# A change to a kernel

A Trainium2 kernel in raw Bass. Each change is traced through the code before it is run; then its result is given, and at the end why.

## The inputs

From the reference program:

~~~python
D_MODEL = 1024
BATCH = 1
SEQ = 512
DEPTH = 1
D_HEAD = 64
NSA_HEADS = 8
NSA_KV_HEADS = 2
NSA_GROUP = NSA_HEADS // NSA_KV_HEADS
D_NSA = NSA_HEADS * D_HEAD
D_KV = NSA_KV_HEADS * D_HEAD
N_BRANCH = 3
N_GATES = NSA_HEADS * N_BRANCH
CMP_BLOCK = 32
CMP_STRIDE = 16
CMP_HIDDEN = 256
SEL_BLOCK = 64
SEL_TOPK = 16
WINDOW = 512
Q_BLOCK = 64
GMLP_GROUPS = 8
GMLP_GROUP_DIM = 64
D_GMLP = GMLP_GROUPS * GMLP_GROUP_DIM
CHUNK = 128
D_MIX = D_NSA + D_GMLP
D_PROJ = D_NSA + 6 * D_KV + N_GATES + 2 * D_GMLP
SPLITS = (D_NSA, D_NSA + D_KV, D_NSA + 2 * D_KV, D_NSA + 3 * D_KV, D_NSA + 4 * D_KV, D_NSA + 5 * D_KV, D_NSA + 6 * D_KV, D_NSA + 6 * D_KV + N_GATES)
REL_BUCKETS = 32
REL_MAX_DIST = 128
D_FF = 2816
CONV_WIDTH = 3
EPS = 1e-6
NEG_INF = -1e30
FORCED_SCORE = 1e4
_first_inputs = first_inputs
_narrow_inputs = first_inputs
DEPTH_2 = 2
CHUNK_2 = 64
Q_BLOCK_2 = 128
ROPE_THETA = 10000.0
RMS_EPS = 1e-6
A_HEADS = D_MODEL // 128
A_HEAD_DIM = 64
IDX_HEADS = 8
def setup_inputs(seed=0):
    out = dict(first_inputs(seed))
    for name, value in second_inputs(seed + 1).items():
        if name != "x":
            out[name + "_2"] = value
    for name, value in third_inputs(seed + 2).items():
        if name != "x":
            out[name + "_3"] = value
    return out
def setup_inputs(seed=0):
    import zlib
    import numpy as np
    out = dict(_drawn_inputs(seed))
    spreads = {}
    factors = {'cmp_b1_k': 3.767, 'k_norm_cmp': 2.838}
    for name, (base, spread) in spreads.items():
        noise = np.random.default_rng([zlib.crc32(name.encode()), seed]).standard_normal(out[name].shape)
        drawn = base * np.exp(spread * noise) if base else spread * noise
        out[name] = jnp.asarray(drawn.astype(out[name].dtype))
    for name, factor in factors.items():
        out[name] = (out[name] * factor).astype(out[name].dtype)
    return out
~~~

## The kernel

This version passes the check below. Parts that the changes do not touch are left out, as marked.

~~~python
import math
from contextlib import ExitStack, contextmanager
import numpy as np
import concourse.bass as bass
from concourse import mybir
from concourse.alu_op_type import AluOpType as ALU
F32 = mybir.dt.float32
ACT = mybir.ActivationFunctionType
AX_X = mybir.AxisListType.X
P = 128
T = 512
TT = T // P
# ... lines 13 to 26 left out
RING_AT = H_AT + 2 * KD * T
# ... lines 28 to 30 left out
WORK_AT = CONST_AT + CONST_WORDS
# ... lines 32 to 45 left out
        self.psum = nc.alloc_psum_tensor("psum", [P, BANKS, BANK], F32)
# ... lines 47 to 95 left out
    def __init__(self, engine, sem, base=0):
        self.engine, self.sem, self.base, self.n = engine, sem, base, 0
# ... lines 98 to 107 left out
    engine.nop(nofuse=True)
def pairs(n):
    return n // 2, n % 2
def norm_stage(core, ones, gain, out=None, following=None):
# ... lines 112 to 118 left out
    with stage(nc, *UNIT_SEMS, "squared_act", "squared_dve", "summed", "warm", "mean_ready", "root_ready",
               "inverted", "normed", "rounded", "rests", starts=UNIT_STARTS) as (block, *sems):
        squared_act, squared_dve, summed, warm, mean_ready, root_ready, inverted, normed, rounded, rests = sems[8:]
        def rest(engine, k):
            engine.wait_ge(rounded, k + 1)
            engine.tensor_tensor(core.h_lo[:, k, :], whole[:, k, :], core.h_hi[:, k, :].bitcast(F32),
                                 ALU.subtract).then_inc(rests, 1)
# ... lines 126 to 129 left out
        def _(act):
# ... lines 131 to 136 left out
            for k in range(KD if out is None else 0):
                act.wait_ge(normed, k + 1)
                nc.scalar.activation(core.h_hi[:, k, :], whole[:, k, :], ACT.Copy).then_inc(rounded, 1)
# ... lines 140 to 172 left out
def round_unit(core, act, sems, c, half, per, a=1, n=UNIT):
# ... lines 174 to 176 left out
    hi = core.w_hi[:, half, :].rearrange("p (a b) -> p a b", a=a)[:, :, 0:n]
    core.nc.scalar.activation(hi, core.raw(half, a)[:, :, 0:n], ACT.Copy).then_inc(rounded[half], 1)
def rest_unit(core, dve, sems, c, half, a=1, n=UNIT):
    rounded, split = sems[2:4], sems[4:6]
    dve.wait_ge(rounded[half], c + 1)
    hi, lo = (w[:, half, :].rearrange("p (a b) -> p a b", a=a)[:, :, 0:n] for w in (core.w_hi, core.w_lo))
    core.nc.vector.tensor_tensor(lo, core.raw(half, a)[:, :, 0:n], hi.bitcast(F32), ALU.subtract
                                 ).then_inc(split[half], 1)
def load_following(core, sp, sems, following, done):
    for half, (a, src) in enumerate(following or ()):
        load_unit(core, sp, sems, done[half], half, a, src)
    for half in range(2 if following else 0):
# ... lines 189 to 191 left out
        a, src = following[0]
# ... lines 193 to 195 left out
        a, src = following[0]
# ... lines 197 to 205 left out
        starts.update(loaded0=16, loaded1=16)
    if prepared == SPLIT:
        starts.update(rounded0=1, split0=2)
# ... lines 209 to 216 left out
def walk(engine, n, visit, ahead=None, first=None):
# ... lines 218 to 233 left out
    nc.tensor.matmul(bank, l_hi, r_hi, start=start, stop=False)
    nc.tensor.matmul(bank, l_hi, r_lo, start=False, stop=False)
    return nc.tensor.matmul(bank, l_lo, r_hi, start=False, stop=stop)
def seen(core, half, a, k, lo, hi):
    b = UNIT // a
    return [w[:, half, k * b + lo:k * b + hi] for w in (core.w_hi, core.w_lo)]
def project(core, weight, cols, dst, func, conv=None, to_tokens=False, prepared=0, following=None):
# ... lines 241 to 331 left out
def rows_product(core, src, tiles, weight, finish, prepared=0, following=None, loads=(), add=None):
    nc = core.nc
    units = tiles // 2
# ... lines 335 to 338 left out
    with stage(nc, *UNIT_SEMS, "source_rounded", "banks_full", "finished", "extra_in", "added",
# ... lines 340 to 378 left out
        def _(act):
            def split(c, j):
                for half in halves(c):
                    hold(act, used[half], c + 1)
                    nc.scalar.activation(core.s_hi[:, half, :, :], src[:, bass.ds(4 * c + 2 * half, 2), :],
                                         ACT.Copy).then_inc(source_rounded, 1)
# ... lines 385 to 390 left out
        def _(dve):
            def split(c, j):
                for half in halves(c):
                    dve.wait_ge(source_rounded, 2 * c + half + 1)
                    source_rest = nc.vector.tensor_tensor(
                        core.s_lo[:, half, :, :], src[:, bass.ds(4 * c + 2 * half, 2), :],
                        core.s_hi[:, half, :, :].bitcast(F32), ALU.subtract)
# ... lines 398 to 412 left out
DH = 64
LAYERS_2 = 2
A_HEADS, IDX_HEADS, IDX_DIM, B_HEADS = 8, 8, 32, 4
# ... lines 416 to 429 left out
CT = CHUNK_COLS // P
class Ring:
    SEMS = ("loaded0", "loaded1", "rounded0", "rounded1", "split0", "split1", "used0", "used1")
    STARTS = {"split0": 1, "split1": 1, "used0": 1, "used1": 1}
    def __init__(self, core, sems, ready=0, turn=0):
        self.core = core
        self.loaded, self.rounded, self.split, self.used = sems[0:2], sems[2:4], sems[4:6], sems[6:8]
        self.units, self.uses, self.turn, self.ready = [0, 0], [0, 0], turn, ready
    def take(self, counts, uses):
        return Units(self, counts, uses)
class Units:
    def __init__(self, ring, counts, uses):
        self.ring, self.core = ring, ring.core
# ... lines 443 to 446 left out
        for half, s in enumerate(self.slots):
# ... lines 448 to 454 left out
    def round(self, act, c, half, per, a=1, n=UNIT):
# ... lines 456 to 458 left out
        hi = self.core.w_hi[:, s, :].rearrange("p (a b) -> p a b", a=a)[:, :, 0:n]
        self.core.nc.scalar.activation(hi, self.core.raw(s, a)[:, :, 0:n], ACT.Copy).then_inc(r.rounded[s], 1)
    def rest(self, dve, c, half, a=1, n=UNIT):
        s, r = self.slots[half], self.ring
        dve.wait_ge(r.rounded[s], self.at[half] + c + 1)
        hi, lo = (w[:, s, :].rearrange("p (a b) -> p a b", a=a)[:, :, 0:n] for w in (self.core.w_hi, self.core.w_lo))
        self.core.nc.vector.tensor_tensor(lo, self.core.raw(s, a)[:, :, 0:n], hi.bitcast(F32), ALU.subtract
# ... lines 466 to 473 left out
    def seen(self, half, a, k, lo, hi):
        return seen(self.core, self.slots[half], a, k, lo, hi)
    def used(self, ins, half):
        ins.then_inc(self.ring.used[self.slots[half]], 1)
class Rows:
    SEMS = ("source_rounded",)
    FIRST = (4, 5, 6, 7, 0, 1, 2, 3)
    def __init__(self, ring, src, tiles, weight, sems, source_ready=None, banks_free=None):
        self.core, self.src, self.weight = ring.core, src, weight
# ... lines 483 to 486 left out
        self.units = ring.take(counts, [counts[h] + (KD - 1 if h == last else 0) for h in range(2)])
# ... lines 488 to 506 left out
        core, units = self.core, self.units
# ... lines 508 to 521 left out
    def split_source(self, act, c, half):
# ... lines 523 to 527 left out
        self.core.nc.scalar.activation(self.core.s_hi[:, s, :, :], self.src[:, bass.ds(4 * c + 2 * half, 2), :], ACT.Copy
                                       ).then_inc(self.source_rounded, 1)
    def source_rest(self, dve, c, half):
        s = self.units.slots[half]
        dve.wait_ge(self.source_rounded, 2 * c + half + 1)
        return self.core.nc.vector.tensor_tensor(
            self.core.s_lo[:, s, :, :], self.src[:, bass.ds(4 * c + 2 * half, 2), :],
            self.core.s_hi[:, s, :, :].bitcast(F32), ALU.subtract)
# ... lines 536 to 562 left out
        c, half = self.last
        self.units.wait_used(engine, half, c + m + 1)
class Norm:
    SEMS = ("residual", "gained", "rested", "squared", "summed", "sum_ready", "mean_ready", "root_ready", "inverted")
    def __init__(self, core, ones, rows, gain, by_token, sems):
        self.core, self.ones, self.rows, self.gain, self.by_token = core, ones, rows, gain, by_token is not None
# ... lines 569 to 577 left out
    def gain_up(self, act, k):
        act.wait_ge(self.residual, k + 1)
        self.core.nc.scalar.activation(self.core.h_hi[:, k, :], self.core.x[:, k, :], ACT.Copy,
                                       scale=self.gain[:, k:k + 1]).then_inc(self.gained, 1)
    def rest(self, dve, k):
        dve.wait_ge(self.gained, k + 1)
        self.core.nc.vector.scalar_tensor_tensor(
            out=self.core.h_lo[:, k, :], in0=self.core.x[:, k, :], scalar=self.gain[:, k:k + 1],
            in1=self.core.h_hi[:, k, :].bitcast(F32), op0=ALU.mult, op1=ALU.subtract).then_inc(self.rested, 1)
# ... lines 587 to 637 left out
class Gated:
    SEMS = ("scaled", "silus", "made", "biased", "convolved", "conv_steps")
    STARTS = {"made": CT + 1}
    def __init__(self, ring, norm, gate_w, up_w, hidden, conv, sems):
        self.core, self.norm, self.weights, self.hidden = ring.core, norm, (gate_w, up_w), hidden
        self.taps, self.width, self.bias = conv if conv else (None, 0, None)
        self.conv = conv
        self.units = ring.take((FF_CHUNKS,) * 2, (CT * FF_CHUNKS,) * 2)
# ... lines 646 to 655 left out
        core = self.core
# ... lines 657 to 659 left out
        norm, units = self.norm, self.units
# ... lines 661 to 708 left out
        nc, scratch, width, units = self.core.nc, self.scratch, self.width, self.units
# ... lines 710 to 746 left out
        units, norm = self.units, self.norm
# ... lines 748 to 761 left out
        units, norm = self.units, self.norm
# ... lines 763 to 787 left out
class Tokens:
    SEMS = ("stored",)
    def __init__(self, ring, norm, weight, dst, sems):
        self.core, self.norm, self.weight, self.dst = ring.core, norm, weight, dst
        n = len(CHUNKS_2)
        self.units = ring.take((n, n), (n, 4 * n))
# ... lines 794 to 802 left out
        core, n = self.core, CHUNKS_2[c][1]
# ... lines 804 to 807 left out
        norm, units = self.norm, self.units
# ... lines 809 to 845 left out
    def store(self, act, c, m):
# ... lines 847 to 850 left out
        to, bank = self.dst[:, m, at:at + n], self.bank(c, m)
# ... lines 852 to 855 left out
        self.core.nc.scalar.activation(to, bank, ACT.Copy, scale=self.norm.stat[:, m:m + 1]).then_inc(self.stored, 1)
# ... lines 857 to 882 left out
class Select:
    SEMS = ("flipped", "rounded", "rested", "doubled", "dotted", "relued", "weighed", "scaled", "masked", "picked", "dve_steps", "pool_steps")
    STARTS = {"picked": 3}
# ... lines 886 to 890 left out
    def __init__(self, core, picker, pr, stored, rope, chunk_mask, ident, sems):
        self.core, self.picker, self.pr, self.stored, self.rope = core, picker, pr, stored, rope
        self.chunk_mask, self.ident = chunk_mask, ident
        (self.flipped, self.rounded, self.rested, self.doubled, self.dotted, self.relued, self.weighed, self.scaled, self.masked, self.picked,
# ... lines 895 to 904 left out
    def parts(self, n):
        hi, twice, lo = (self.qT[IDX_DIM * r:IDX_DIM * (r + 1), n, :] for r in range(3))
        return (hi, twice, lo) if n < IDX_HEADS else (hi, lo, twice)
# ... lines 908 to 910 left out
        core, nc = self.core, self.core.nc
# ... lines 912 to 931 left out
    def on_scalar(self, act, s, m):
        core, nc = self.core, self.core.nc
        for n in self.flips_at(s, m):
            act.wait_ge(self.flipped, n + 1)
            nc.scalar.activation(self.parts(n)[0], core.bank(6 + n % 2)[0:IDX_DIM, :], ACT.Copy).then_inc(self.rounded, 1)
        for n in self.jobs_at(s, m):
            nk = P * (self.JOBS[n][0] + 1)
            act.wait_ge(self.dotted, n + 1)
            if n >= 4:
                act.wait_ge(self.weighed, n - 3)
            nc.scalar.activation(self.relu[:, n % 4, 0:nk], core.bank(6 + n % 2)[:, 0:nk], ACT.Relu
                                 ).then_inc(self.relued, 1)
    def on_vector(self, dve, s):
# ... lines 945 to 957 left out
        for m in range(4):
            for n in self.flips_at(s, m):
                hi, twice, lo = self.parts(n)
                dve.wait_ge(self.rounded, n + 1)
                nc.vector.tensor_tensor(lo, self.core.bank(6 + n % 2)[0:IDX_DIM, :], hi.bitcast(F32), ALU.subtract
# ... lines 963 to 968 left out
    def weigh(self, dve, n):
# ... lines 970 to 974 left out
        if h == 0:
            nc.vector.tensor_scalar(acc, relu, weight, None, ALU.mult).then_inc(self.weighed, 1)
        else:
            dve.wait_ge(self.weighed, n)
            nc.vector.scalar_tensor_tensor(out=acc, in0=relu, scalar=weight, in1=acc,
                                           op0=ALU.mult, op1=ALU.add).then_inc(self.weighed, 1)
        if h == IDX_HEADS - 1:
            dve.wait_ge(self.weighed, n + 1)
            last = acc[:, nk - P:nk]
            nc.vector.tensor_tensor(last, last, self.chunk_mask, ALU.add).then_inc(self.masked, 1)
    def on_pool(self, pool):
        for n in range(IDX_HEADS + 1):
            hi, twice, lo = self.parts(n)
            pool.wait_ge(self.rounded, n + 1)
            self.core.nc.gpsimd.tensor_copy(twice, hi).then_inc(self.doubled, 1)
# ... lines 990 to 994 left out
def dense_chain(core, ones, src, out_w, gain, gate, up, down, conv=None, after=None, prepared=LOADED):
    nc = core.nc
    hidden = core.work(0, KF, T)
    parts = [("ring", Ring.SEMS, Ring.STARTS), ("out", Rows.SEMS, {}), ("norm", Norm.SEMS, {}),
             ("gated", Gated.SEMS, Gated.STARTS), ("down", Rows.SEMS, {})]
    if after:
        parts += [("norm2", Norm.SEMS, {}), ("proj", Tokens.SEMS, {}), ("select", Select.SEMS, Select.STARTS)]
    names = [f"{part}_{n}" for part, sems, _ in parts for n in sems]
    starts = {f"{part}_{n}": v for part, _, own in parts for n, v in own.items()}
    starts.update(ring_loaded0=16, ring_loaded1=16, ring_rounded0=int(prepared == SPLIT))
    with stage(nc, *names, "added", starts=starts) as (block, *all_sems):
        named = dict(zip(names, all_sems))
        added = all_sems[-1]
        own = lambda part, sems: [named[f"{part}_{n}"] for n in sems]
        ring = Ring(core, own("ring", Ring.SEMS), ready=prepared)
        rows_out = Rows(ring, src, KD, out_w, own("out", Rows.SEMS))
        norm = Norm(core, ones, rows_out, gain, None, own("norm", Norm.SEMS))
        gated = Gated(ring, norm, gate, up, hidden, conv, own("gated", Gated.SEMS))
        rows_down = Rows(ring, hidden, KF, down, own("down", Rows.SEMS), gated.hidden_ready, gated.banks_free)
        if after:
            gain2, weight, dst, stats, picker, rope, chunk_mask, ident = after
            norm2 = Norm(core, ones, rows_down, gain2, stats, own("norm2", Norm.SEMS))
            proj = Tokens(ring, norm2, weight, dst, own("proj", Tokens.SEMS))
            select = Select(core, picker, dst, proj.stored, rope, chunk_mask, ident, own("select", Select.SEMS))
# ... lines 1019 to 1060 left out
def flip(core, jobs, ident, following=None, loaded=False, writes=()):
    nc = core.nc
    with stage(nc, "turned", "stored_act", "stored_dve", "written", *UNIT_SEMS,
# ... lines 1064 to 1095 left out
        def _(act):
            if loaded:
                round_following(core, act, sems, following, 0, 1)
            store(act, 0, lambda to, what, scale: nc.scalar.activation(to, what, ACT.Copy, scale=scale))
# ... lines 1100 to 1106 left out
def flip_split(core, jobs, ident, doubled=()):
    nc = core.nc
    with stage(nc, "turned", "rounded", "rested", "copied") as (block, turned, rounded, rested, copied):
        @block.sync
        def _(sp):
            for n, hi, lo in doubled:
                sp.wait_ge(rounded, n)
                sp.dma_start(hi[DH:P].bitcast(F32), hi[0:DH].bitcast(F32)).then_inc(copied, 16)
                sp.wait_ge(rested, n)
                sp.dma_start(lo[DH:P].bitcast(F32), lo[0:DH].bitcast(F32)).then_inc(copied, 16)
            if doubled:
                sp.wait_ge(copied, 32 * len(doubled))
        def bank_of(n, hi):
            c, w = hi.shape
            return core.bank(n % BANKS)[0:c, 0:w]
        @block.tensor
        def _(pe):
            for n, (sources, hi, lo, scale) in enumerate(jobs):
                if n >= BANKS:
                    pe.wait_ge(rested, n - BANKS + 1)
                at, c = 0, hi.shape[0]
# ... lines 1128 to 1133 left out
        def _(act):
            for n, (sources, hi, lo, scale) in enumerate(jobs):
                act.wait_ge(turned, n + 1)
                nc.scalar.activation(hi, bank_of(n, hi), ACT.Copy, scale=1.0 if scale is None else scale
                                     ).then_inc(rounded, 1)
        @block.vector
        def _(dve):
            for n, (sources, hi, lo, scale) in enumerate(jobs):
                dve.wait_ge(rounded, n + 1)
                if scale is None:
                    nc.vector.tensor_tensor(lo, bank_of(n, hi), hi.bitcast(F32), ALU.subtract).then_inc(rested, 1)
                else:
                    nc.vector.scalar_tensor_tensor(out=lo, in0=bank_of(n, hi), scalar=scale, in1=hi.bitcast(F32),
                                                   op0=ALU.mult, op1=ALU.subtract).then_inc(rested, 1)
def attend(core, scratch_at, ident, units, q_of, k_of, v_of, v_jobs, bias_of, out_of, width, scale,
# ... lines 1149 to 1162 left out
    with stage(nc, "v_cleared", "v_ready", "scored", "biased", "exp_done", "turned", "stored_act", "stored_dve",
               "weighed", "inverted", "gated", "out_done", "added", "other_steps",
               starts={"other_steps": started}) as (
            block, v_cleared, v_ready, scored, biased, exp_done, turned, stored_act, stored_dve,
            weighed, inverted, gated, out_done, added, other_steps):
# ... lines 1168 to 1173 left out
        def store(engine, n, put):
            engine.wait_ge(turned, n + 1)
            if n >= DEPTH:
                engine.wait_ge(weighed, n - DEPTH + 1)
# ... lines 1178 to 1180 left out
        def _(pool):
# ... lines 1182 to 1185 left out
            if add_of:
                for g in range(groups):
                    pool.wait_ge(out_done, g + 1)
# ... lines 1189 to 1191 left out
        def _(pe):
            for n in range(steps + 3):
                if n < steps:
# ... lines 1195 to 1197 left out
                    k_hi, k_lo = k_of(u, nk)
                    q = q_of(u)[:, t * P:(t + 1) * P]
                    nc.tensor.matmul(core.bank(n % DEPTH)[:, 0:nk], q, k_hi, start=True, stop=False)
                    nc.tensor.matmul(core.bank(n % DEPTH)[:, 0:nk], q, k_lo, start=False, stop=True).then_inc(scored, 1)
# ... lines 1202 to 1209 left out
                if n >= 3:
# ... lines 1211 to 1216 left out
                    if g >= 2:
                        pe.wait_ge(out_done, g - 1)
# ... lines 1219 to 1222 left out
                    mm.then_inc(weighed, 1)
        @block.vector
        def _(dve):
            def finish(g):
                bank = core.bank(6 + g % 2).rearrange("p (t w) -> p t w", t=per_bank)
                f = factors[:, g % 2, 0:per_bank].unsqueeze(2)
                dve.wait_ge(weighed, per_bank * (g + 1))
# ... lines 1230 to 1236 left out
                nc.vector.tensor_tensor(out_of(g), bank[:, :, 0:width], f.broadcast_to([P, per_bank, width]), ALU.mult
                                        ).then_inc(out_done, 1)
# ... lines 1239 to 1265 left out
def attend_layer(core, scratch_at, ident, pr, q_at, k_at, q_split, k_hi, k_lo, v_of, bias_of, out_of, width, scale, dve_from,
                 beside):
# ... lines 1268 to 1271 left out
    units = A_HEADS
# ... lines 1273 to 1287 left out
    def split_after(n):
        j = early + n // 2
        return j if n % 2 and j < splits else None
    def parts(j):
        u = j // 2
        bank = split_bank(j)
        if j % 2:
# ... lines 1295 to 1303 stand in the diff
            by = [sum(by_dve(m) == who for m in range(n + 1)) for who in (False, True)]
            if by_dve(n):
                engine.wait_ge(stored_dve, by[1])
            else:
                engine.wait_ge(stored_act, by[0])
        def store(engine, n, put):
            engine.wait_ge(turned, n + 1)
            if n >= DEPTH:
                engine.wait_ge(weighed, n - DEPTH + 1)
            kw = keys(n)
# ... lines 1314 to 1328 stand in the diff
            beside.on_pool(pool)
        @block.tensor
        def _(pe):
            def split(j):
                u = j // 2
                if j >= 3:
                    pe.wait_ge(rested, last_on_bank(j) + 1)
                for t in range(TT):
                    at = (k_at, q_at)[j % 2] + DH * u
                    mm = nc.tensor.transpose(split_bank(j)[0:DH, t * P:(t + 1) * P], pr[:, t, at:at + DH], ident)
                mm.then_inc(split_turned, 1)
            for j in range(early):
                split(j)
            for n in range(steps + 3):
                if n < steps:
# ... lines 1344 to 1350 stand in the diff
                    nc.tensor.matmul(core.bank(n % DEPTH)[:, 0:nk], q, k_hi[:, u, 0:nk], start=True, stop=False)
                    nc.tensor.matmul(core.bank(n % DEPTH)[:, 0:nk], q, k_lo[:, u, 0:nk], start=False, stop=True
                                     ).then_inc(scored, 1)
                if 2 <= n < steps + 2:
                    s = n - 2
                    pe.wait_ge(exp_done, s + 1)
                    if s >= 2:
# ... lines 1358 to 1361 left out
                if n >= 3:
# ... lines 1363 to 1366 left out
                    if s == 0:
                        beside.wait_ones(pe)
                        pe.wait_ge(rested, early)
                    if g >= 2:
                        pe.wait_ge(out_done, g - 1)
                    for c in range(t + 1):
                        mm = nc.tensor.matmul(core.bank(6 + g % 2)[:, at:at + columns],
                                              pt[:, s % DEPTH, c * P:(c + 1) * P], v_of(u, c, columns),
                                              start=(c == 0), stop=(c == t))
                    mm.then_inc(weighed, 1)
                if split_after(n):
                    split(split_after(n))
        @block.vector
        def _(dve):
# ... lines 1381 to 1386 stand in the diff
                f = factors[:, g % 2, 0:per_bank].unsqueeze(2)
                dve.wait_ge(weighed, per_bank * (g + 1))
                nc.vector.reciprocal(f, bank[:, :, width:width + 1]).then_inc(inverted, 1)
                dve.wait_ge(inverted, g + 1)
                nc.vector.tensor_tensor(out_of(g), bank[:, :, 0:width], f.broadcast_to([P, per_bank, width]), ALU.mult
                                        ).then_inc(out_done, 1)
            for j in range(early):
                rest(j)
            for n in range(steps + 4):
                if n < steps:
                    u, t, nk = n // TT, n % TT, keys(n)
                    dve.wait_ge(scored, n + 1)
                    if n == 0:
                        beside.wait_bias(dve)
# ... lines 1401 to 1405 left out
                    beside.on_vector(dve, n)
                if n and split_after(n - 1):
                    rest(split_after(n - 1))
                if 2 <= n < steps + 2 and by_dve(n - 2):
                    store(dve, n - 2, nc.vector.tensor_copy).then_inc(stored_dve, 1)
                if n >= 4 and (n - 4) % per_bank == per_bank - 1:
                    finish((n - 4) // per_bank)
        @block.scalar
        def _(act):
# ... lines 1415 to 1420 stand in the diff
            for n in range(steps + 2):
                if n >= 2 and not by_dve(n - 2):
                    store(act, n - 2, nc.scalar.copy).then_inc(stored_act, 1)
                if n < steps:
                    nk = keys(n)
                    act.wait_ge(biased, n + 1)
                    if n >= DEPTH:
                        act.wait_ge(turned, n - DEPTH + 1)
                    nc.scalar.activation(pb[:, n % DEPTH, 0:nk], sb[:, n % DEPTH, 0:nk], ACT.Exp, scale=-1.0,
                                         bias=stats[:, n % 4, :]).then_inc(exp_done, 1)
                    beside.on_scalar(act, n)
# ... lines 1432 to 1449 left out
def load_columns(core, rows_at, groups, ident, loads=(), jobs=()):
# ... lines 1451 to 1461 left out
        for src in entries:
# ... lines 1463 to 1470 left out
Q_HEADS, KV = 8, 2
# ... lines 1472 to 1488 left out
def head_norms(core, views, at, loads=(), following=None):
# ... lines 1490 to 1507 left out
    with stage(nc, "squared_act", "squared", "summed", "mean_ready", "root_ready", "inverted", "scaled", "loaded") as (
# ... lines 1509 to 1531 left out
        def _(dve):
            own = pieces[1::2] if by_act else pieces
            for x, s, m, width in own:
# ... lines 1535 to 1712 left out
def compressed_attention(core, at, turned_at, ident, q_of, k_hi, k_lo, blocked, bias, gates, row_valid, mixed):
# ... lines 1714 to 1720 left out
    with stage(nc, "cleared", "valid_ready", "scored", "biased", "top_ready", "shifted", "exp_done", "summed", "inverted",
               "gated", "weighted", "turned", "turned_act", "turned_dve", "weighed", "stored_act", "stored_dve") as (
            block, cleared, valid_ready, scored, biased, top_ready, shifted, exp_done, summed, inverted,
            gated, weighted, turned, turned_act, turned_dve, weighed, stored_act, stored_dve):
# ... lines 1725 to 1728 left out
        def _(pe):
            for t in range(TT):
                for h in range(Q_HEADS):
                    cell = core.bank(t)[:, h * CMP_ROWS:(h + 1) * CMP_ROWS]
                    q = q_of(h)[:, t * P:(t + 1) * P]
                    nc.tensor.matmul(cell, q, k_hi[:, h // GROUP, :], start=True, stop=False)
                    mm = nc.tensor.matmul(cell, q, k_lo[:, h // GROUP, :], start=False, stop=True)
# ... lines 1736 to 1744 left out
            for t in range(TT):
# ... lines 1746 to 1751 left out
                mm.then_inc(weighed, 1)
        @block.vector
        def _(dve):
# ... lines 1755 to 1769 left out
            nc.vector.tensor_tensor(rows, rows, by_rows(top), ALU.subtract).then_inc(shifted, 1)
# ... lines 1771 to 1782 left out
            for t in (1, 3):
                dve.wait_ge(weighed, t + 1)
                nc.vector.tensor_copy(mixed[:, t, 0:D_Q], core.bank(t)[:, 0:D_Q]).then_inc(stored_dve, 1)
        @block.scalar
        def _(act):
# ... lines 1788 to 1791 left out
            for t in (0, 2):
                act.wait_ge(weighed, t + 1)
                nc.scalar.copy(mixed[:, t, 0:D_Q], core.bank(t)[:, 0:D_Q]).then_inc(stored_act, 1)
def first_block(core, a, scratch_dram, ident, ones, gains, loads, jobs, start):
# ... lines 1796 to 1806 left out
    k_hi = core.over("first_k_hi", WORK_AT + at + 8 * T, 2 * KV, T)
    scratch_at = at + 12 * T
    k_lo = core.over("first_k_lo", WORK_AT + scratch_at, 2 * KV, T)
# ... lines 1810 to 1830 left out
    project(core, w_in, D_PROJ, pr, None, to_tokens=True, prepared=SPLIT)
# ... lines 1832 to 1873 left out
    for b, lo in enumerate((KS_COL, KW_COL)):
        jobs += [([pr[:, t, lo + g * DH:lo + (g + 1) * DH] for t in range(TT)], k_hi[0:DH, b * KV + g, :],
                  k_lo[0:DH, b * KV + g, :], heads_cols[0:DH, 2 + b:3 + b]) for g in range(KV)]
    jobs += [([pr[:, t, Q_COL + h * DH:Q_COL + (h + 1) * DH] for t in range(TT)], q_split[0:DH, h, :],
              q_split[DH:P, h, :], None) for h in range(Q_HEADS)]
    flip_split(core, jobs, ident, [(KV, kc_hi[:, :, 0:CMP_N], kc_lo[:, :, 0:CMP_N]),
                                   (2 * KV, k_hi[:, 0:KV, :], k_lo[:, 0:KV, :]),
                                   (3 * KV, k_hi[:, KV:2 * KV, :], k_lo[:, KV:2 * KV, :])])
# ... lines 1882 to 1888 left out
    attend(core, WORK_AT + attend_at, ident, len(unit),
           q_of=lambda u: q_split[:, unit[u][2], :],
           k_of=lambda u, n: (k_hi[:, unit[u][1] * KV + unit[u][0], 0:n], k_lo[:, unit[u][1] * KV + unit[u][0], 0:n]),
# ... lines 1892 to 1907 left out
    half = d // 2
# ... lines 1909 to 1927 left out
class Picker:
    TILES = range(1, TT)
    def __init__(self, core, scratch_at):
        self.core = core
# ... lines 1932 to 1937 left out
    STARTED = len(TILES) * (EARLY + 1)
# ... lines 1939 to 1953 left out
class Choose:
    SEMS = ("ones_ready", "masked", "loaded", "late", "chosen")
    STARTS = {"late": Picker.STARTED}
    def __init__(self, core, picker, picks, chunk_mask, loads, ones):
        self.core, self.picker, self.picks, self.chunk_mask, self.loads = core, picker, picks, chunk_mask, loads
# ... lines 1959 to 1963 left out
    def on_sync(self, sp):
        for dst, src in self.loads:
            sp.dma_start(dst, src).then_inc(self.loaded, 16)
# ... lines 1967 to 1989 left out
class Difference:
    SEMS = ("lam_steps", "mean_ready", "root_ready", "exponents", "exps", "lam_ready", "differed", "squared", "summed",
            "reciprocal_ready", "normed", "gain_ready", "cleared", "loaded")
    STARTS = {}
# ... lines 1994 to 1996 left out
        self.core, self.ob, self.mixed, self.lam, self.words = core, ob, mixed, lam, words
# ... lines 1998 to 2010 left out
    def on_sync(self, sp):
        if self.zeros:
            sp.wait_ge(self.cleared, len(self.zeros))
        for dst, src in self.loads:
            sp.dma_start(dst, src).then_inc(self.loaded, 16)
# ... lines 2016 to 2033 left out
    def on_vector(self, dve, n):
# ... lines 2035 to 2040 left out
        if n == 2:
            dve.wait_ge(self.exps, 1)
            v.tensor_tensor(words[:, 4:5], words[:, 3:4], words[:, 2:3], ALU.subtract).then_inc(self.lam_steps, 1)
            dve.wait_ge(self.lam_steps, 1)
            v.tensor_tensor(words[:, 5:6], words[:, 4:5], words[:, 6:7], ALU.subtract).then_inc(self.lam_ready, 1)
# ... lines 2046 to 2072 left out
def second_block(core, a, tables, gains, chunk_mask, ident, ones, third):
# ... lines 2074 to 2078 left out
    q_split, k_hi, k_lo = (core.over(n, RING_AT + 8 * T * m, A_HEADS, T)
# ... lines 2080 to 2083 left out
    core.const_used = WORK_AT - 4 * DH - 10
# ... lines 2085 to 2088 left out
    for layer in range(LAYERS_2):
# ... lines 2090 to 2095 left out
        attend_layer(core, scratch_at, ident, pr, QB_AT, KB_AT, q_split, k_hi, k_lo,
# ... lines 2097 to 2099 left out
                     width=2 * DH, scale=DH ** -0.5, dve_from=A_HEADS * TT, beside=choose)
# ... lines 2101 to 2103 left out
        attend_layer(core, scratch_at, ident, pr, QA_AT, KA_AT, q_split, k_hi, k_lo,
# ... lines 2105 to 2107 left out
                     width=DH, scale=DH ** -0.5, dve_from=A_HEADS * TT // 2, beside=difference)
# ... lines 2109 to 2160 left out
    SEMS = ("stored", "based", "convolved", "conv_steps", "spilled0", "spilled1")
    CONVOLVED, BY_TOKEN, BY_FEATURE = range(3)
    def __init__(self, ring, plan, conv, banks, staging, sems):
        self.core, self.plan, self.banks, self.staging = ring.core, plan, banks, staging
# ... lines 2165 to 2168 left out
        self.units = ring.take((n, n), (n, 4 * n))
# ... lines 2170 to 2189 left out
        core, f = self.core, half * KD // 2 + k
# ... lines 2191 to 2198 left out
        c, half = divmod(s, 2)
# ... lines 2200 to 2269 left out
class States:
    SEMS = ("small_cleared", "small_in", "residual_saved", "small_rounded", "small_split", "made", "emptied_act", "emptied_dve", "decay_steps", "ready",
            "exp_done", "coefficient", "beta_done", "sums_ready", "rows_saved", "tokens_ready", "ends_ready", "factors",
            "clipped", "decayed", "timed", "weighted", "ends", "state_steps", "pool_steps", "added", "gated", "squared", "mean_ready", "root_ready",
            "inverted", "scaled_act", "scaled_dve",
            "rows_in0", "rows_in1", "rows_in2", "rows_in3", "rows_in4", "rows_in5")
# ... lines 2276 to 2291 left out
        self.core, self.columns, self.ident, self.keep, self.d_skip = core, columns, ident, keep, d_skip
# ... lines 2293 to 2334 left out
        engine.wait_ge(self.emptied_dve, sum(self.by_dve(k, w) for _, k, w in self.JOBS[0:n + 1]))
# ... lines 2336 to 2346 left out
        for dst, src in self.small_loads:
            sp.dma_start(dst, src).then_inc(self.small_in, 16)
    def on_sync(self, sp, s):
        if s == 4:
            sp.wait_ge(self.residual_final, KD)
            sp.dma_start(self.x_dram, self.core.x).then_inc(self.residual_saved, 16)
        if s == 7:
            sp.wait_ge(self.sums_ready, TT)
            sp.wait_ge(self.beta_done, 1)
            sp.dma_start(self.rows_dram, self.sums[0:S_HEADS, :]).then_inc(self.rows_saved, 16)
            sp.dma_start(self.delta_dram[:, 0, :], self.sums[G_ROW:G_ROW + G_HEADS, :]).then_inc(self.rows_saved, 16)
            sp.dma_start(self.delta_dram[:, 1, :], self.beta).then_inc(self.rows_saved, 16)
            sp.wait_ge(self.rows_saved, 48)
            sp.wait_ge(self.residual_saved, 16)
        for h in self.HEADS.get(s - 1, ()):
            if h >= self.RING:
                self.wait_made(sp, "head", h - self.RING)
            sp.dma_start(self.decay[:, h % self.RING, :], self.rows_dram[h].partition_broadcast(P)
                         ).then_inc(self.rows_in[h % self.RING], 16)
# ... lines 2366 to 2369 left out
        core, nc = self.core, self.core.nc
        n, bank = self.index[kind, which], self.bank(kind, which)
# ... lines 2372 to 2443 left out
    def keep_y(self, act, k):
        self.wait_made(act, "turn_y", k)
        self.core.nc.scalar.activation(self.y_T[:, k, :], self.bank("turn_y", k), ACT.Copy, scale=self.norm_cols[:, k:k + 1]
                                       ).then_inc(self.emptied_act, 1)
    def scale_y(self, act, t, g):
        y = self.xs[:, t, g * 4 * P:(g + 1) * 4 * P]
        n = g * TT + t
        self.core.nc.scalar.activation(y, y, ACT.Copy, scale=self.ms[:, 2, n:n + 1]).then_inc(self.scaled_act, 1)
# ... lines 2452 to 2456 left out
    def on_scalar(self, act, s):
        nc = self.core.nc
        if s == 0:
            act.wait_ge(self.small_in, 16 * len(self.small_loads))
            nc.scalar.activation(self.small_hi, self.small_w.rearrange("p k n -> p (k n)"), ACT.Copy
# ... lines 2462 to 2509 left out
    def start(self, dve, s):
        nc = self.core.nc
        if s == 0:
            self.steps = Count(dve, self.decay_steps)
            dve.wait_ge(self.small_rounded, 1)
            nc.vector.tensor_tensor(self.small_lo, self.small_w.rearrange("p k n -> p (k n)"), self.small_hi.bitcast(F32),
                                    ALU.subtract).then_inc(self.small_split, 1)
# ... lines 2517 to 2520 left out
        if s == 6:
# ... lines 2522 to 2526 left out
            nc.vector.tensor_tensor(self.to_end, self.last[:, :, 0:S_HEADS], self.sums_tok[:, :, 0:S_HEADS], ALU.subtract
# ... lines 2528 to 2534 left out
        bank = self.bank("small", 0)
# ... lines 2536 to 2617 left out
        bank, to = self.bank("state", (g, j)), self.state[:, j, :]
# ... lines 2619 to 2702 left out
class TwoNorms:
    SEMS = ("paired", "residual", "squared", "total", "mean_ready", "root_ready", "steps", "inverted", "diag_act", "diag_dve",
            "spread", "whole", "rounded", "rested", "final")
    def __init__(self, core, ident, ones, rows, first, second, words, sems):
        self.core, self.ident, self.ones, self.rows, self.first, self.second = core, ident, ones, rows, first, second
# ... lines 2708 to 2758 left out
    def roots(self, act):
# ... lines 2760 to 2764 left out
        for t in range(TT):
            nc.scalar.activation(self.diag[:, 0, t, :], self.ident, ACT.Copy, scale=s[:, 5, t:t + 1]).then_inc(self.diag_act, 1)
# ... lines 2767 to 2779 left out
    def round(self, act, k):
        act.wait_ge(self.whole, k + 1)
        self.core.nc.scalar.activation(self.core.h_hi[:, k, :], self.full[:, k, :], ACT.Copy).then_inc(self.rounded, 1)
    def rest(self, dve, k):
        dve.wait_ge(self.rounded, k + 1)
        self.core.nc.vector.tensor_tensor(self.core.h_lo[:, k, :], self.full[:, k, :], self.core.h_hi[:, k, :].bitcast(F32),
                                          ALU.subtract).then_inc(self.rested, 1)
# ... lines 2787 to 2794 left out
def chain_into_states(core, ident, ones, src, out_w, gain, gate, up, down, first, second, words, plan, conv, following, states):
    nc = core.nc
    hidden = core.work(0, KF, T)
    parts = [("ring", Ring.SEMS, Ring.STARTS), ("out", Rows.SEMS, {}), ("norm", Norm.SEMS, {}),
             ("gated", Gated.SEMS, Gated.STARTS), ("down", Rows.SEMS, {}), ("norms", TwoNorms.SEMS, {}),
# ... lines 2800 to 2803 left out
    with stage(nc, *names, starts=starts) as (block, *all_sems):
        named = dict(zip(names, all_sems))
        own = lambda part, sems: [named[f"{part}_{n}"] for n in sems]
# ... lines 2807 to 2813 left out
        rider = States(core, columns, ident, residual_final=norms.final, sems=own("states", States.SEMS), **states)
# ... lines 2815 to 2898 left out
class Deltas:
# ... lines 2900 to 2936 left out
    def on_sync(self, sp, s):
        if s == 2:
            sp.dma_start(self.merged_dram, self.merged).then_inc(self.merged_saved, 16)
        if s == self.INVERT + 3:
            sp.wait_ge(self.factors_ready, 1)
            sp.dma_start(self.factors_dram, self.factors).then_inc(self.factors_saved, 16)
            sp.wait_ge(self.factors_saved, 16)
            sp.wait_ge(self.merged_saved, 16)
            half = G_HEADS // 2
            for first, to, sem in ((G_HEADS, self.k_spread, self.k_factors), (0, self.q_spread, self.q_factors)):
                for n in (0, half):
                    sp.dma_start(to[:, n:n + half, :], self.factors_dram[first + n:first + n + half].partition_broadcast(P)
                                 ).then_inc(sem, 16)
        for h in self.heads(s - self.ROWS_AHEAD):
            if h >= 3:
                sp.wait_ge(self.queries_scaled, h - 2)
                sp.wait_ge(self.products, 2 * (h - 2))
            sp.dma_start(self.spread[:, h % 3], self.rows_dram[h].partition_broadcast(P)).then_inc(self.rows_in[h % 3], 16)
# ... lines 2955 to 3072 left out
def delta_front(core, plan, conv, staging, **deltas):
# ... lines 3074 to 3078 left out
    with stage(nc, *names, starts=starts) as (block, *all_sems):
        named = dict(zip(names, all_sems))
        own = lambda part, sems: [named[f"{part}_{n}"] for n in sems]
        ring = Ring(core, own("ring", Ring.SEMS), ready=SPLIT)
        columns = Columns(ring, plan, conv, TILE_BANKS, staging, own("columns", Columns.SEMS))
        rider = Deltas(core, columns, sems=own("deltas", Deltas.SEMS), **deltas)
# ... lines 3085 to 3170 left out
def delta_solve(core, ident, level_masks, couple_T, inverse_T, loads, **inputs):
# ... lines 3172 to 3183 left out
    with stage(nc, "joined", "part_ready", "part_stored", "updates", "updated", "first_turned", "turned", "turned_stored",
# ... lines 3185 to 3187 left out
        side = Inputs(core, inverse_T=inverse_T, sems=own, **inputs)
# ... lines 3189 to 3263 left out
        def _(dve):
            eye = ident.unsqueeze(1).broadcast_to([P, TT, P])
            side.factors(dve)
            for i in bodies:
                if i:
                    dve.wait_ge(finished, WIDE * i)
                for u in range(WIDE):
                    dve.wait_ge(part_ready, in_all(i, 0, u))
                    nc.vector.tensor_tensor(tiled(inv[:, u, :]), eye, tiled(core.bank(u)), ALU.subtract).then_inc(updated, 1)
# ... lines 3273 to 3604 left out
~~~

## The check

Each version is built for the chip and then run in the instruction-level simulator with its race detector on. The run must end, and the outputs must be finite and agree with the reference within bounds. A version can fail by a data race, a semaphore race, a deadlock, NaN or inf, wrong values, a read of memory that it has not written, or a refusal by the build. The simulator fills memory that was never written with NaN and refuses most reads of bytes that still belong to an earlier tile. The race detector takes semaphore waits and drains, with what follows from them, as order. Queue order serves between TensorE's matmuls and transposes, except in the row-tile case below; on another engine it does not order a compute instruction's write after an earlier compute instruction's read, whatever the distance. It also counts as data races, when nothing orders them, two engines on one PSUM bank and 32-partition quadrant, reads included; two matmuls from different row tiles of one tiling mode into one bank and quadrant; and two Pool instructions in which different Q7 cores both read or both write the same 16 partitions, the cores being counted from each operand's start partition. A wait on an engine's compute instruction covers its earlier compute instructions. Most reads of SBUF or PSUM bytes last written under another tensor's name are refused, padding included.

## Change 1, to the kernel above

~~~diff
--- before.py
+++ after.py
@@ -1295,9 +1295,9 @@
             return bank[0:DH], q_split[0:DH, u, :], q_split[DH:P, u, :]
         return bank[0:DH], k_hi[0:DH, u, :], k_lo[0:DH, u, :]
     with stage(nc, "split_turned", "rounded", "rested", "scored", "biased", "exp_done", "turned", "stored_act", "stored_dve",
-               "weighed", "inverted", "out_done", "copied0", "copied1", *beside.SEMS, starts=beside.STARTS) as (
+               "weighed", "inverted", "out_done", "doubled_act", "doubled_dve", "copied0", "copied1", *beside.SEMS, starts=beside.STARTS) as (
             block, split_turned, rounded, rested, scored, biased, exp_done, turned, stored_act, stored_dve,
-            weighed, inverted, out_done, *own):
+            weighed, inverted, out_done, doubled_act, doubled_dve, *own):
         copied, own = own[0:2], own[2:]
         beside.take(own)
         def stored(engine, n):
@@ -1314,15 +1314,16 @@
             return put(pt[:, n % DEPTH, 0:kw], core.bank(3 + n % 2)[:, 0:kw])
         @block.sync
         def _(sp):
-            beside.on_sync(sp)
-            for u in range(units):
-                if u >= 2:
-                    sp.wait_ge(copied[u % 2], 32 * (u // 2))
+            for u in range(1, units):
+                if u >= 3:
+                    sp.wait_ge(copied[u % 2], 32 * ((u - 1) // 2))
                 for ready, k in ((rounded, k_hi), (rested, k_lo)):
                     sp.wait_ge(ready, 2 * u + 1)
                     sp.dma_start(k[DH:P, u, :].bitcast(F32), k[0:DH, u, :].bitcast(F32)).then_inc(copied[u % 2], 16)
+                if u == 1:
+                    beside.on_sync(sp)
             for half in range(2):
-                sp.wait_ge(copied[half], 32 * (units // 2))
+                sp.wait_ge(copied[half], 32 * ((units - 1 + half) // 2))
             beside.end_sync(sp)
         @block.gpsimd
         def _(pool):
@@ -1344,7 +1345,11 @@
                     u, t, nk = n // TT, n % TT, keys(n)
                     if t == 0:
                         pe.wait_ge(rested, 2 * u + 2)
-                        pe.wait_ge(copied[u % 2], 32 * (u // 2 + 1))
+                        if u:
+                            pe.wait_ge(copied[u % 2], 32 * ((u + 1) // 2))
+                        else:
+                            pe.wait_ge(doubled_act, 1)
+                            pe.wait_ge(doubled_dve, 1)
                     if n >= DEPTH:
                         pe.wait_ge(biased, n - DEPTH + 1)
                     q = q_split[:, u, t * P:(t + 1) * P]
@@ -1381,6 +1386,8 @@
             def rest(j):
                 src, hi, lo = parts(j)
                 dve.wait_ge(rounded, j + 1)
+                if j == 0:
+                    nc.vector.tensor_tensor(k_lo[DH:P, 0, :], src, hi.bitcast(F32), ALU.subtract).then_inc(doubled_dve, 1)
                 nc.vector.tensor_tensor(lo, src, hi.bitcast(F32), ALU.subtract).then_inc(rested, 1)
             def finish(g):
                 bank = core.bank(6 + g % 2).rearrange("p (t w) -> p t w", t=per_bank)
@@ -1415,6 +1422,8 @@
             def rounding(j):
                 src, hi, lo = parts(j)
                 act.wait_ge(split_turned, j + 1)
+                if j == 0:
+                    nc.scalar.activation(k_hi[DH:P, 0, :], src, ACT.Copy).then_inc(doubled_act, 1)
                 nc.scalar.activation(hi, src, ACT.Copy).then_inc(rounded, 1)
             for j in range(early):
                 rounding(j)
~~~

### Trace

1. The diff, hunk by hunk.
   - Stage header: adds semaphores `doubled_act` and `doubled_dve` before `copied0`, and unpacks them before `*own`.
   - Sync queue: the copy loop starts at u = 1, the throttle and final waits get new counts, and `beside.on_sync(sp)` moves behind the copies of u = 1.
   - PE: at t = 0, unit 0 waits on the two new semaphores, and other units wait on `copied[u % 2]` with new counts.
   - Vector `rest(0)`: an extra subtract into `k_lo[DH:P, 0, :]`.
   - Scalar `rounding(0)`: an extra Copy into `k_hi[DH:P, 0, :]`.

2. Unpacking. The strings run `... "out_done", "doubled_act", "doubled_dve", "copied0", "copied1", *beside.SEMS`. The targets run `inverted, out_done, doubled_act, doubled_dve, *own`. So `own[0:2]` is still copied0 and copied1, and `own[2:]` is still beside's set. The stage holds 16 names plus at most 14 for `Difference`. The chain stage with `States` names far more than 30. The header closes.

3. Copy counts, with `units = A_HEADS` = 8 and each unit adding 2 × 16 = 32.
   - Slot 1 takes u = 1, 3, 5, 7 and reaches 32, 64, 96, 128. Slot 0 takes u = 2, 4, 6 and reaches 32, 64, 96.
   - PE waits `32 * ((u + 1) // 2)`: u=1 gives 32, u=2 gives 32, u=3 gives 64, u=4 gives 64, u=6 gives 96, u=7 gives 128. Each equals the total through that unit in its slot.
   - The final waits `32 * ((units - 1 + half) // 2)` are 96 for half 0 and 128 for half 1, which are the slot totals.

4. Can a wait be met by the wrong increments? The skill's DMA page warns that two transfers in flight on one semaphore can fill a count early. The throttle for u ≥ 3 is `32 * ((u - 1) // 2)`: u=3 waits slot 1 at 32, u=4 waits slot 0 at 32, u=5 waits 64, u=6 waits 64, u=7 waits 96. Each is the full count of every earlier unit in that slot, so only one unit per slot is in flight. Each unit's full 32 is awaited, which both of its DMAs must complete. No partial count is used.

5. Who writes unit 0's upper half now? `k_hi[:, 0, :]` and `k_lo[:, 0, :]` are read by the score matmuls over all 128 partitions. The lower 64 come from `rounding(0)` and `rest(0)`, and PE has `pe.wait_ge(rested, 2 * u + 2)` = 2. The upper 64 of `k_hi` come from the new Copy, awaited by `doubled_act` ≥ 1. The upper 64 of `k_lo` come from the new subtract, awaited by `doubled_dve` ≥ 1. Each semaphore has one increment. Both writes use the same tensor names that the matmuls read, so no byte keeps an older name. j = 0 is the k part of unit 0: `parts(0)` has j % 2 == 0 and returns the `k_hi`/`k_lo` line.

6. Are the values the same? The Copy reads the same `src` with the same function and the same output tensor as the regular rounding, so the upper half is bit-equal to the lower. The new subtract reads `src` and the lower `hi` and writes `k_lo`, the same as the regular one. The DMA formerly copied those bytes. The values are equal.

7. Operand legality. The new Copy takes PSUM partitions 0–63 and writes SBUF 64–127. The new subtract takes PSUM 0–63 and SBUF 0–63 and writes 64–127. The odd parts already make this shift on Vector: `q_split[DH:P, u, :]` from `bank[0:DH]`. Only one SBUF tensor input and one PSUM input stand in the subtract, so neither the two-PSUM rule nor the skill's different-quadrant hang applies. For Scalar, the shift uses one start address per operand and a start of 64, the same operand form. No printed rule ties input and output partitions.

8. Order around the new instructions. The Scalar Copy follows `act.wait_ge(split_turned, 1)` and precedes the regular one; both only read the bank. The subtract stands after `dve.wait_ge(rounded, 1)`. That wait covers the regular Copy and, by completion of the earlier instruction, the new one, so Scalar is off the bank when Vector reads it. It reads `k_hi[0:DH]`, written by the Copy that raises `rounded`. PE reuses the bank only after `rested` of its last user, which stands after the new subtract in Vector's queue. While Vector reads bank j = 0, PE may be on j = 1 or 2. The `if j >= 3` guard shows that the first three splits have no reuse wait and so use distinct banks. No collision arises.

9. The moved `beside.on_sync(sp)`. Vector at n = 0 executes `beside.wait_bias(dve)`, which may need the loads. The loads now stand behind u = 1, whose copies need `rounded` ≥ 3 and `rested` ≥ 3, meaning j = 2. Is `rest(2)` before that wait on Vector? It is if early ≥ 3, and the definition of `early` is left out.
   - The printed loops bound it. PE needs `rested` ≥ 2u + 2 at step 4u before `scored` reaches 4u + 1. Vector runs `rest(split_after(n - 1))` in iteration n, after `dve.wait_ge(scored, n + 1)`.
   - With early = 2, j = 2u + 1 is `split_after(4u - 1)`, so its rest sits in iteration 4u behind `scored` 4u + 1, a cycle in the passing kernel.
   - With early = 3, it is `split_after(4u - 3)`, done in iteration 4u − 2. So early is at least 3.

10. Does the early chain itself lean on the loads? On PE, `split(j)` for j < 3 waits nothing. On Scalar, `rounding(j)` waits only `split_turned`. On Vector, `rest(j)` waits only `rounded`. All stand before the step loops, so `rested` reaches 3 with no help from beside, SP issues u = 1's copies, then the loads go out and `wait_bias` and `wait_ones` can be met.

11. `Difference.on_sync` waits `self.cleared` first. Before the change, all copies, unit 0's included, stood behind that wait, so clearing could not need any score. Now u = 2 and later stand behind it, a weaker demand. Step 8, which first needs u = 2, comes after. `Choose.on_sync` has only DMA starts. The consumers' waits on `loaded` are unchanged and their counts do not depend on issue time; the remaining beside lines are left out.

12. Weighing. The riskiest new access is the matmul read of `k_hi[DH:P, 0, :]`, closed by `pe.wait_ge(doubled_act, 1)`, with its twin `pe.wait_ge(doubled_dve, 1)`. The riskiest move is the later loads, closed by early ≥ 3. Counts, names and values agree, and no fault was found. The forecast is that the version passes, with the small remaining risk in the unprinted parts of `beside`.

Verdict before the run: it passes the check (chance of passing: 92 in 100).

### Result

The version passed the check. It also gave the right result on a Trainium2 chip.

## Why change 1 passed

A near version failed with a data race:

~~~text
PsumBankConflict: PSUM bank conflict (core 0): DVE READ(psum) and the earlier Activation READ(psum) both use PSUM bank 5, partitions 0-31, and nothing orders them: the earlier instruction is Activation instruction #420 and engine DVE is only synchronized with Activation instructions through #419.
Prior Instruction I-7998 : ACT Activation out=[dt.float32r@second_k_hi_7193_set+262144:[[4096, 64], [1, 512]]] in=[dt.float32@psum_set+2560:[[4096, 64], [1, 512]], 0, 1, 0] func=ActivationFunctionType.Copy  update:S[doubled_act_I-7195]++1
[cut]
~~~

From that version to this one:

~~~diff
--- before.py
+++ after.py
@@ -1387,7 +1387,7 @@
                 src, hi, lo = parts(j)
                 dve.wait_ge(rounded, j + 1)
-                nc.vector.tensor_tensor(lo, src, hi.bitcast(F32), ALU.subtract).then_inc(rested, 1)
                 if j == 0:
                     nc.vector.tensor_tensor(k_lo[DH:P, 0, :], src, hi.bitcast(F32), ALU.subtract).then_inc(doubled_dve, 1)
+                nc.vector.tensor_tensor(lo, src, hi.bitcast(F32), ALU.subtract).then_inc(rested, 1)
             def finish(g):
                 bank = core.bank(6 + g % 2).rearrange("p (t w) -> p t w", t=per_bank)
@@ -1423,7 +1423,7 @@
                 src, hi, lo = parts(j)
                 act.wait_ge(split_turned, j + 1)
-                nc.scalar.activation(hi, src, ACT.Copy).then_inc(rounded, 1)
                 if j == 0:
                     nc.scalar.activation(k_hi[DH:P, 0, :], src, ACT.Copy).then_inc(doubled_act, 1)
+                nc.scalar.activation(hi, src, ACT.Copy).then_inc(rounded, 1)
             for j in range(early):
                 rounding(j)
~~~

The place most easily broken is the extra Scalar read of PSUM in `rounding(0)`. The rule, from the check and repeated by the message, is that two engines on one bank and 32-partition quadrant need an order, reads included. The PSUM skill page measured ScalarE read against VectorE read as a collision too.

Vector waits only on `rounded`: `dve.wait_ge(rounded, j + 1)`. It never waits on `doubled_act`. A wait on an engine's compute instruction covers its earlier compute instructions, so with Vector waiting only on `rounded` the extra Copy must stand before the Copy that raises `rounded`, as it does here.

In the near version the extra Copy stood after it. The message names it: Activation #420, writing `second_k_hi` and raising `doubled_act`, reading `psum_set+2560`, and 2560 / 512 is bank 5. Vector was ordered only through #419, the `rounded` Copy. The Vector read is likely one of `rest(0)`'s subtracts; the message does not print it.

The Vector hunk keeps the same pattern: `rested` now follows both subtracts, so a TensorE wait on `rested` covers both bank reads. The order with `rested` first was not run alone; `pe.wait_ge(doubled_dve, 1)` might also have covered it, depending on `early`, whose definition is not printed.

Matmul reads of the upper half are held by `pe.wait_ge(doubled_act, 1)` and `pe.wait_ge(doubled_dve, 1)`.

The trace in hindsight. The forecast was right. Step 8 decided it: it put the Scalar Copy before the one that raises `rounded`, and the extra subtract before `rested`, which are the two orders the near version reversed.

Recounted: copy totals of 96 and 128, the throttles 32, 32, 64, 64, 96, and 16 names plus 14 hold.

Step 8 also leaned on the left-out bodies of `split_bank` and `last_on_bank`. Step 11 leaned on left-out lines of `Difference` and `Choose`. Step 9 derived `early` of at least 3 from printed loops. Step 7's Scalar shift from partitions 0–63 to 64–127 rested on analogy with Vector; the build, the simulator and the chip run settle that it works. The pass also settles that the moved `beside.on_sync(sp)` does not deadlock.

Step 12 named the matmul read as riskiest, although the near version broke at the bank read.

To carry over. When a second read of a PSUM bank is added on an engine whose semaphore hands the bank to another engine, check that the added read stands before the instruction that raises that semaphore, or that the other engine waits on the added read's own semaphore.
